# A change to a kernel

A Trainium2 kernel in raw Bass. Each change is traced through the code before it is run; then its result is given, and at the end why.

## The inputs

From the reference program:

~~~python
D_MODEL = 1024
BATCH = 1
SEQ = 256
DEPTH = 2
DEC_BATCH = 8
DEC_SEQ = 1
PAST_LEN = 2048
PAGE_SIZE = 128
N_LAYERS_A = (DEPTH + 1) // 2
N_LAYERS_B = DEPTH // 2
DN_HEADS = 8
DN_DK = 128
DN_DV = 128
DN_QK_W = DN_HEADS * DN_DK
DN_V_W = DN_HEADS * DN_DV
CONV_WIDTH = 4
CONV_CH = 2 * DN_QK_W + DN_V_W
CHUNK = 64
POOL_WINDOWS = (2, 4, 8, 16)
POOL_GROUPS = len(POOL_WINDOWS)
POOL_W = D_MODEL
POOL_GW = POOL_W // POOL_GROUPS
POOL_BUF = max(POOL_WINDOWS) - 1
N_MEM = 256
X_HEADS = 4
X_DH = 128
X_W = X_HEADS * X_DH
D_FF = 2816
N_EXPERTS = 8
TOP_K = 2
D_FF_EXPERT = 3584
A_IN_W = CONV_CH + DN_V_W + 2 * DN_HEADS + X_W
A_MIX_W = DN_V_W + X_W
B_IN_W = POOL_W + X_W
B_MIX_W = POOL_W + X_W
EPS = 1e-6
kernel_name = "hybrid_deltanet_pool_memxattn_decode_step"
_drawn_inputs = setup_inputs
def setup_inputs(seed: int = 0) -> dict:
    key = jax.random.key(seed)
    ks = iter(jax.random.split(key, 40))
    def nrm(shape, scale):
        return jax.random.normal(next(ks), shape, jnp.float32) * scale
    def gain(shape):
        return 1.0 + nrm(shape, 0.1)
    na, nb = N_LAYERS_A, N_LAYERS_B
    return {
        'x_prompt': nrm((BATCH, SEQ, D_MODEL), 1.0),
        'x_sample': nrm((DEC_BATCH, DEC_SEQ, D_MODEL), 1.0),
        'state_dn': nrm((na, DEC_BATCH, DN_HEADS, DN_DK, DN_DV), 0.1),
        'state_dn_conv': nrm((na, DEC_BATCH, CONV_WIDTH - 1, CONV_CH), 1.0),
        'state_pool': nrm((nb, DEC_BATCH, POOL_BUF, POOL_W), 1.0),
        'cache_mem_k': nrm((DEPTH, DEC_BATCH, N_MEM, X_HEADS, X_DH), 1.0),
        'cache_mem_v': nrm((DEPTH, DEC_BATCH, N_MEM, X_HEADS, X_DH), 1.0),
        'mem_prompt': nrm((BATCH, N_MEM, D_MODEL), 1.0),
        'a_norm1': gain((na, D_MODEL)),
        'a_w_in': nrm((na, D_MODEL, A_IN_W), D_MODEL ** -0.5),
        'a_conv_w': nrm((na, CONV_WIDTH, CONV_CH), CONV_WIDTH ** -0.5),
        'a_a_log': jnp.log(jax.random.uniform(next(ks), (na, DN_HEADS), jnp.float32, 1.0, 16.0)),
        'a_dt_bias': -4.0 + nrm((na, DN_HEADS), 0.5),
        'a_o_norm': gain((na, DN_DV)),
        'a_w_out': nrm((na, A_MIX_W, D_MODEL), A_MIX_W ** -0.5),
        'a_norm2': gain((na, D_MODEL)),
        'a_ffn_wi': nrm((na, D_MODEL, 2 * D_FF), D_MODEL ** -0.5),
        'a_ffn_wo': nrm((na, D_FF, D_MODEL), D_FF ** -0.5),
        'b_norm1': gain((nb, D_MODEL)),
        'b_w_in': nrm((nb, D_MODEL, B_IN_W), D_MODEL ** -0.5),
        'b_pool_w': nrm((nb, POOL_GROUPS, POOL_GW, POOL_GW), POOL_GW ** -0.5),
        'b_pool_scale': gain((nb, POOL_W)),
        'b_w_out': nrm((nb, B_MIX_W, D_MODEL), B_MIX_W ** -0.5),
        'b_norm2': gain((nb, D_MODEL)),
        'b_router': nrm((nb, D_MODEL, N_EXPERTS), D_MODEL ** -0.5),
        'b_moe_wi': nrm((nb, N_EXPERTS, D_MODEL, 2 * D_FF_EXPERT), D_MODEL ** -0.5),
        'b_moe_wo': nrm((nb, N_EXPERTS, D_FF_EXPERT, D_MODEL), D_FF_EXPERT ** -0.5),
        'm_norm': gain((DEPTH, D_MODEL)),
        'm_w_k': nrm((DEPTH, D_MODEL, X_W), D_MODEL ** -0.5),
        'm_w_v': nrm((DEPTH, D_MODEL, X_W), D_MODEL ** -0.5),
        'final_norm': gain((D_MODEL,)),
    }
def setup_inputs(seed=0):
    import zlib
    import numpy as np
    out = dict(_drawn_inputs(seed))
    spreads = {}
    factors = {}
    for name, (base, spread) in spreads.items():
        noise = np.random.default_rng([zlib.crc32(name.encode()), seed]).standard_normal(out[name].shape)
        drawn = base * np.exp(spread * noise) if base else spread * noise
        out[name] = __import__('jax').numpy.asarray(drawn.astype(out[name].dtype))
    for name, factor in factors.items():
        out[name] = (out[name] * factor).astype(out[name].dtype)
    return out
~~~

## The kernel

This version passes the check below. Parts that the changes do not touch are left out, as marked.

~~~python
from contextlib import ExitStack
import numpy as np
import concourse.bass as bass
from concourse import mybir
F32 = mybir.dt.float32
F32R = mybir.dt.float32r
I32 = mybir.dt.int32
ALU = mybir.AluOpType
ACT = mybir.ActivationFunctionType
AX = mybir.AxisListType.X
P = 128
D = 1024
KD = D // P
SEQ, NS = 256, 8
T = SEQ + NS
H = 8
NCH = SEQ // P
CW = 4
CT = 24
PRE = CW - 1 + SEQ + CW * NS
ACTW = PRE - (CW - 1)
S0 = SEQ + CW - 1
XH = 4
NM = 256
MT = NM // P
BH = NS * XH
DBH = NS * H
FF = 2816
FT = FF // P
E = 8
FE = 3584
FCN = FE // 512
KE = FE // P
C = P
ROUNDS = -(-T // C)
PW = 15
PCOL = PW + SEQ + (PW + 1) * NS
EPS = 1e-6
DCH = 2048
DRAW = 2
DSET = 2
ARENA = DRAW * DCH + DSET * 2 * DCH
WREG = 28672
PERX = 42
NUP, NDOWN = 28, 14
XCH = 2048
XRAW = 7
XSET = 3
assert PERX % XRAW == 0 and PERX % XSET == 0
TURNED = {4 * f + 10: f for f in range(FE // 512 - 1)} | {32: FE // 512 - 1}
NLVL = 7
KINDS = [("mkv", 8, 2048, True), ("a_in", 18, 2048, True), ("kc0", 4, 2048, False), ("vc0", 4, 2048, False),
# ... lines 53 to 55 left out
DENSE = [(kind, i) for kind, n, _, _ in KINDS for i in range(n)]
ND = len(DENSE)
AT = {c: n for n, c in enumerate(DENSE)}
WIDTH = {kind: w for kind, _, w, _ in KINDS}
SPLIT = {kind: x for kind, _, _, x in KINDS}
HALVED = [n for n, (kind, _) in enumerate(DENSE) if SPLIT[kind]]
TURN = {n: q for q, n in enumerate(HALVED)}
RUN = {n: ("mkv", "a_in").count(k) or 2 * ("a_out", "wi", "wo", "b_in").count(k) or 3 for n, (k, _) in enumerate(DENSE)}
CHUNKS = {"aout": "a_out", "wo": "wo", "bout": "b_out"}
CIDENT, CTRI, CSTRI, CNEG, CLVL = 0, P, 2 * P, 3 * P, 4 * P
CIOTA = CLVL + NLVL * P
CTIE = CIOTA + P
CINV = CTIE + E * E
CN = CINV + 4 * 16
GA1, GA2, GB1, GB2, GFIN, GM0, GM1, GPS = (8 * i for i in range(8))
GON = 64
GTAP = 65
GALOG = GTAP + CT * CW
GDT = GALOG + H
GN = GDT + H
def build(nc, ins, outs):
    ctx = ExitStack()
    with ctx:
        def sb(name, n, dt=F32):
            return ctx.enter_context(nc.sbuf_tensor(name, [P, n], dt))
        def sem(name):
            return ctx.enter_context(nc.semaphore(name))
# ... lines 83 to 87 left out
        epsc = sb("epsc", 1)
        pick = sb("pick", 31)
        small = sb("small", 840)
        nsteps_i = sb("nsteps_i", 1, I32)
# ... lines 92 to 95 left out
        def at(name, off, n, dt):
            return nc.alloc_sbuf_tensor_at(name, [P, n], dt, offset=base + 4 * off)
# ... lines 98 to 106 left out
        PP = [ctx.enter_context(nc.psum_tensor(f"PP{i}", [P, 1024], F32)) for i in range(4)]
        def bank(b):
            return PP[b // 2][:, (b % 2) * 512:(b % 2) * 512 + 512]
# ... lines 110 to 113 left out
        iota = consts[:, CIOTA:CIOTA + P]
        h = hbuf[:, :].rearrange("p (k t) -> p k t", k=KD)
        u = ubuf[:, :].rearrange("p (k t) -> p k t", k=KD)
        def cut(buf, at, n):
            return buf[:, at:at + n]
# ... lines 119 to 125 left out
        memh = [at(f"memh{i}", arena + 4096 * i, 2048, F32R) for i in range(2)]
        meml = [at(f"meml{i}", arena + 4096 * i + 2048, 2048, F32R) for i in range(2)]
# ... lines 128 to 135 left out
        GEN = 1056 + 3168 + 4 * 1024 + 648 + 8100
        gbase = (nc.sbuf_base + 63) // 64 * 64
        sb("activations", GEN + 32)
        def gat_(name, off, n, dt=F32):
            return nc.alloc_sbuf_tensor_at(name, [P, n], dt, offset=gbase + 4 * off)
# ... lines 141 to 151 left out
        SC = 8968
        SCN = GEN - SC
        memT = cut(gen, 1056, KD * NM).rearrange("p (k t) -> p k t", k=KD)
        sq = cut(gen, SC, KD * T)
        rt = cut(gen, SC + 2112, 264)
        rs = cut(gen, SC + 2376, 264)
        memn = [cut(gen, SC + 2640 + 2048 * i, 2048).rearrange("p (k t) -> p k t", k=KD) for i in range(2)]
# ... lines 159 to 170 left out
        DS = SC + 4096
# ... lines 172 to 196 left out
        disp = cut(gen, 13312, 384).rearrange("p (t c) -> p t c", t=3)
# ... lines 198 to 205 left out
        NSTX = (ROUNDS + 1) * E
        posx = cut(ring, tail + 608, NSTX * 3).rearrange("p (s t) -> p s t", t=3)
# ... lines 208 to 228 left out
        def s(name):
            if name not in names:
                names[name] = sem(name)
            return names[name]
        block = ctx.enter_context(nc.Block())
        def read_by(n):
            kind, i = DENSE[n]
            return {"mkv": ("mkv_mm", 2 * (i + 1)), "a_in": ("ain_mm", 2 * (i + 1)),
                    "kc0": ("cache_mm", i + 1), "vc0": ("cache_mm", i + 5),
                    "a_out": ("aout_mm", i + 1), "wi": ("wi_mm", i + 1), "wo": ("wo_mm", i + 1),
                    "b_in": ("bin_mm", 2 * (i + 1)), "pool": ("pm_mm", 8),
                    "kc1": ("cache_mm", i + 9), "vc1": ("cache_mm", i + 13), "b_out": ("bout_mm", i + 1)}[kind]
        def arrived(eng, n):
            eng.wait_ge(slot_loaded[n % DRAW], 16 * (n // DRAW + 1))
            return draw[n % DRAW][:, 0:WIDTH[DENSE[n][0]]]
        def halves(n):
            q, w = TURN[n], WIDTH[DENSE[n][0]]
            return dhi[q % DSET][:, 0:w], dlo[q % DSET][:, 0:w]
        def dense_high(a, n):
            x, q = arrived(a, n), TURN[n]
            if q >= DSET:
                name, count = read_by(HALVED[q - DSET])
                a.wait_ge(s(name), count)
            a.activation(halves(n)[0], x, ACT.Copy).then_inc(s("d_hi"), 1)
        def dense_low(v, n):
            v.wait_ge(s("d_hi"), TURN[n] + 1)
            high, low = halves(n)
            v.tensor_tensor(low, draw[n % DRAW][:, 0:WIDTH[DENSE[n][0]]], high.bitcast(F32), ALU.subtract)\
                .then_inc(s("d_lo"), 1)
        wi_e = ins["wi_e"].rearrange("e (k p) n -> e p k n", p=P)
        wo_e = ins["wo_e"].rearrange("e (k p) n -> e p k n", p=P)
        def expert_source(e, c):
            if c < NUP:
                col = (c // 2 % 2) * FE + (c // 4) * 512
                k = 4 * (c % 2)
                return wi_e[bass.ds(e, 1), :, k:k + 4, col:col + 512].rearrange("e p k n -> p (e k) n")
            k = 2 * (c - NUP)
            return wo_e[bass.ds(e, 1), :, k:k + 2, :].rearrange("e p k n -> p (e k) n")
        def as_chunk(buf, c):
            return buf.rearrange("p (k n) -> p k n", n=512 if c < NUP else D)
        def raw_of(c):
            return cut(raw, (c % XRAW) * XCH, XCH)
        def new_state(v, g):
            v.wait_ge(s("sd_outer"), g + 1)
            for x in range(4):
                sl = state[:, (4 * g + x) * P:(4 * g + x + 1) * P]
                ins_ = v.scalar_tensor_tensor(out=sl, in0=sl, scalar=sgb[:, 4 * g + x:4 * g + x + 1],
                                              in1=bank(2 + g % 2)[:, x * P:(x + 1) * P], op0=ALU.mult, op1=ALU.add)
            ins_.then_inc(s("state_new"), 1)
        @block.sync
        def _(sp):
# ... lines 280 to 299 left out
            def load(e, c, before):
                before()
                sp.dma_start(as_chunk(raw_of(c), c), expert_source(e, c)).then_inc(raw_loaded[c % XRAW], 16)
            def step(e, after, st):
                for c in range(XSET, PERX):
                    load(e, c, lambda: sp.wait_ge(s("w_lo"), st * PERX + (c - XRAW + 1)))
                for c in range(XSET):
                    load(after, c, lambda: sp.wait_ge(s("w_lo"), st * PERX + (PERX + c - XRAW + 1)))
            sp.wait_ge(s("wo_mm"), KD)
            for c in range(PERX + XSET):
                load(c // PERX, c % PERX, lambda: sp.wait_ge(s("w_lo"), c - XRAW + 1) if c >= XRAW else None)
            with sp.Fori(1, E - 1) as e:
                step(e, e + 1, e)
            step(E - 1, 0, E - 1)
            sp.wait_ge(s("steps_known"), 1)
            n_rounds = sp.value_load(nsteps_i[0:1, 0:1], min_val=1, max_val=ROUNDS)
            with sp.If(n_rounds > 1):
# ... lines 317 to 326 left out
        def _(pool):
            pool.memset(ones[:, :], 1.0).then_inc(s("ones_set"), 1)
            pool.memset(epsc[:, :], EPS).then_inc(s("ones_set"), 1)
            pool.memset(pick[:, 0:15], 0.0).then_inc(s("ones_set"), 1)
            pool.memset(pick[:, 16:31], 0.0).then_inc(s("ones_set"), 1)
            pool.memset(pick[:, 15:16], 1.0).then_inc(s("ones_set"), 1)
            def store(dst, src):
                pool.dma_start(dst, src).then_inc(s("outputs_stored"), 16)
            pool.wait_ge(s("mem_kv"), 16)
            for l in range(2):
# ... lines 337 to 360 left out
        def _(a):
            own = [0]
            def link(ins_):
                own[0] += 1
                ins_.then_inc(s("act_own"), 1)
                a.wait_ge(s("act_own"), own[0])
            def norm(i, src, n, ready, scale, eps_in=epsc, sqb=None, rtb=None):
                sqb = sq if sqb is None else sqb
                rtb = rt if rtb is None else rtb
                for k in range(KD):
                    ready(k)
                    a.activation(sqb[:, k * n:(k + 1) * n], src[:, k, :], ACT.Square).then_inc(s("norm_sq"), 1)
                a.wait_ge(s("norm_ss"), i + 1)
                a.activation(rtb[:, 0:n], bank(0)[:, 0:n], ACT.Sqrt, bias=epsc[:, 0:1], scale=scale)\
                    .then_inc(s("norm_rt"), 1)
            a.wait_ge(s("ones_set"), 2)
            a.wait_ge(s("gains_loaded"), 16)
            def high(dst, src, n, tiles, ready):
                for k in tiles:
                    ready(k)
                    a.activation(dst[:, k * n:(k + 1) * n], src[:, k, :], ACT.Copy).then_inc(s("m_hi"), 1)
            def next_high(n):
                q = TURN[n] + DSET
                if q < len(HALVED) and RUN[HALVED[q]] == RUN[n]:
                    dense_high(a, HALVED[q])
            norm(0, memT, NM, lambda k: a.wait_ge(s("mem_loaded"), 16), 1.0 / D)
            dense_high(a, 0)
            high(memh[0], memn[0], NM, range(KD), lambda k: a.wait_ge(s("norm_u"), k + 1))
            dense_high(a, 1)
            high(memh[1], memn[1], NM, range(KD), lambda k: a.wait_ge(s("norm_u"), KD + k + 1))
            for g in range(16):
                l, i = g // 8, g % 8
                a.wait_ge(s("mkv_mm"), g + 1)
                if i < 4:
                    a.activation(mk[l][:, i * NM:(i + 1) * NM], bank(i)[:, 0:NM], ACT.Copy).then_inc(s("mem_kv"), 1)
                else:
                    half, x = (i - 4) // 2, i % 2
                    a.activation(mv[l][:, x * 512 + half * 256:x * 512 + half * 256 + 256], bank(i)[:, 0:256], ACT.Copy)\
                        .then_inc(s("mem_kv"), 1)
                if g == 3:
                    for k in range(KD):
                        a.wait_ge(s("x_loaded"), 16)
                        a.activation(sq[:, k * T:(k + 1) * T], h[:, k, :], ACT.Square).then_inc(s("norm_sq"), 1)
                if g == 5:
                    a.wait_ge(s("norm_rs"), 1)
                    a.wait_ge(s("norm_ss"), 2)
                    a.activation(rt[:, 0:T], bank(0)[:, 0:T], ACT.Sqrt, bias=epsc[:, 0:1], scale=1.0 / D)\
                        .then_inc(s("norm_rt"), 1)
                if g == 9:
                    high(uh[0], u, T, range(KD), lambda k: a.wait_ge(s("norm_u"), 2 * KD + k + 1))
                if i % 2:
                    next_high(g // 2)
            a.wait_ge(s("ba_mm"), 1)
            a.wait_ge(s("gba_zero"), 1)
            a.activation(gba[:, 0:2, :], bank(1)[:, 0:32].rearrange("p (t c) -> p t c", t=2), ACT.Copy).then_inc(s("gba_out"), 1)
            a.activation(gba[0:NS, 2, :], bank(1)[0:NS, 32:48], ACT.Copy).then_inc(s("gba_out"), 1)
            a.wait_ge(s("gba_out"), 2)
            a.activation(gb, gba[:, :, 0:8], ACT.Exp, scale=-1.0).then_inc(s("gate_exp"), 1)
            a.activation(gea, gains[:, GALOG:GALOG + H], ACT.Exp).then_inc(s("gate_exp"), 1)
            a.wait_ge(s("gate_ax"), 1)
            link(a.activation(ge, gax, ACT.Exp, scale=-1.0))
            a.activation(gl, ge, ACT.Ln, bias=ones[:, 0:1]).then_inc(s("gate_exp"), 1)
            a.wait_ge(s("convbuf_loaded"), 16)
            smp = pre[:, :, CW - 1 + SEQ:PRE].rearrange("p m (b j) -> p m b j", j=CW)
# ... lines 425 to 427 left out
            def silu_of(m):
                a.wait_ge(s("conv_done"), m + 1)
                a.activation(act[:, m, :], act[:, m, :], ACT.Silu).then_inc(s("conv_silu"), 1)
            for t in range(36):
# ... lines 432 to 444 left out
                if 0 <= t - 9 < 2 * H:
                    a.wait_ge(s("conv_silu"), t - 8)
                    a.activation(sqq[:, (t - 9) * ACTW:(t - 8) * ACTW], act[:, t - 9, :], ACT.Square).then_inc(s("l2_sq"), 1)
            a.wait_ge(s("l2_mm"), 1)
            a.activation(l2root[0:2 * H, :], bank(4)[0:2 * H, 0:ACTW], ACT.Sqrt, bias=epsc[0:2 * H, 0:1]).then_inc(s("head_rt"), 1)
            a.wait_ge(s("coef_dif"), 1)
            for dst, src in ((ceG, cG), (ctail, cdl), (ceGl, cgt[:, 0:16]), (sgb[:, 0:64], sgt[:, 0:64])):
                a.activation(dst, src, ACT.Exp).then_inc(s("coef_exp"), 1)
            def attention(l, between=lambda: None):
                Pr = Pr_of[l]
                a.wait_ge(s("diag_zero"), 1)
# ... lines 456 to 484 left out
            for c in range(NCH):
                a.wait_ge(s("dl_neg"), c + 1)
                for x in range(H):
                    a.activation(DTb[:, x * P:(x + 1) * P], MLb[:, x * P:(x + 1) * P], ACT.Exp,
                                 bias=cnG[:, c * H + x:c * H + x + 1]).then_inc(s("dl_dt"), 1)
                a.activation(Xb, PP[0][:, :], ACT.Exp).then_inc(s("dl_eg"), 1)
                for lv in range(1, NLVL + 1):
# ... lines 492 to 511 left out
            for x in range(H):
                a.activation(sq[:, x * T:(x + 1) * T], cat[:, x, :], ACT.Square).then_inc(s("on_sq"), 1)
            a.wait_ge(s("on_mm"), 1)
            a.activation(rt[0:H, :], bank(0)[0:H, 0:T], ACT.Sqrt, bias=epsc[0:H, 0:1], scale=1.0 / P).then_inc(s("head_rt"), 1)
# ... lines 516 to 522 left out
            def residual_norm(i, name, last):
                for t in range(KD + 1):
                    if t < KD:
                        for n in last(t):
                            next_high(n)
                    if t:
                        a.wait_ge(s(f"{name}_h"), t)
                        a.activation(sq[:, (t - 1) * T:t * T], h[:, t - 1, :], ACT.Square).then_inc(s("norm_sq"), 1)
                a.wait_ge(s("norm_ss"), i + 1)
                a.activation(rt[:, 0:T], bank(0)[:, 0:T], ACT.Sqrt, bias=epsc[:, 0:1], scale=1.0 / D).then_inc(s("norm_rt"), 1)
# ... lines 533 to 558 left out
            def pooled():
                a.wait_ge(s("pm_mm"), 8)
                for t in range(8):
                    a.activation(cat[:, t, :], bank(t)[:, 0:T], ACT.Copy, scale=gains[:, GPS + t:GPS + t + 1])\
                        .then_inc(s("pm_cat"), 1)
# ... lines 564 to 570 left out
            for t in range(KD - DSET):
                next_high(AT["b_out", t])
            norm(4, h, T, lambda k: a.wait_ge(s("bout_h"), k + 1), 1.0 / D, sqb=fsq, rtb=frt)
            a.wait_ge(s("outputs_stored"), 32)
            def halve(c, st, again=0):
                a.wait_ge(raw_loaded[c % XRAW], st * (16 * PERX // XRAW) + (16 * (PERX // XRAW * again + c // XRAW + 1)))
                q = c + PERX * again - XSET
                if q >= 0:
                    name, n = ("up_mm", NUP) if q < NUP else ("down_mm", NDOWN)
                    a.wait_ge(s(name), st * n + ((q if q < NUP else q - NUP) + 1))
                a.activation(whi[c % XSET][:, :], raw_of(c), ACT.Copy).then_inc(s("w_hi"), 1)
# ... lines 582 to 594 left out
            def slots():
                a.activation(xsh[:, :], PP[1][:, :], ACT.Copy).then_inc(s("xs_hi"), 1)
            a.wait_ge(s("gat_mm"), 1)
            slots()
            a.wait_ge(s("steps_known"), 1)
            n_rounds = a.value_load(nsteps_i[0:1, 0:1], min_val=1, max_val=ROUNDS)
            with a.Fori(0, n_rounds * E) as st:
# ... lines 602 to 624 left out
        def _(v):
            own = [0]
            def link(ins_):
                own[0] += 1
                ins_.then_inc(s("dve_own"), 1)
                v.wait_ge(s("dve_own"), own[0])
            m_lo = [0]
            def low(dst, high_, src, n, k):
                m_lo[0] += 1
                v.wait_ge(s("m_hi"), m_lo[0])
                v.tensor_tensor(dst[:, k * n:(k + 1) * n], src[:, k, :], high_[:, k * n:(k + 1) * n].bitcast(F32), ALU.subtract)\
                    .then_inc(s("m_lo"), 1)
            def next_low(n):
                q = TURN[n] + DSET
                if q < len(HALVED) and RUN[HALVED[q]] == RUN[n]:
                    dense_low(v, HALVED[q])
            def norm(i, src, n, dsts, rtb=None, rsb=None, halves_=None):
                rtb = rt if rtb is None else rtb
                rsb = rs if rsb is None else rsb
                v.wait_ge(s("norm_rt"), i + 1)
                if i:
                    v.wait_ge(s("norm_u"), (i + 1) * KD)
                v.reciprocal(rsb[:, 0:n], rtb[:, 0:n]).then_inc(s("norm_rs"), 1)
                v.wait_ge(s("norm_rs"), i + 1)
                for dst, g in dsts:
                    for k in range(KD + 2):
                        if k < KD:
                            v.scalar_tensor_tensor(out=dst[:, k, :], in0=src[:, k, :], scalar=gains[:, g + k:g + k + 1],
                                                   in1=rsb[:, 0:n], op0=ALU.mult, op1=ALU.mult).then_inc(s("norm_u"), 1)
                        if k >= 2 and halves_:
                            low(halves_[1], halves_[0], dst, n, k - 2)
            v.memset(gba, 0.0).then_inc(s("gba_zero"), 1)
            v.wait_ge(s("gains_loaded"), 16)
            v.wait_ge(s("mem_loaded"), 16)
            norm(0, memT, NM, [(memn[0], GM0)])
            dense_low(v, 0)
            for k in range(KD):
                v.scalar_tensor_tensor(out=memn[1][:, k, :], in0=memT[:, k, :], scalar=gains[:, GM1 + k:GM1 + k + 1],
                                       in1=rs[:, 0:NM], op0=ALU.mult, op1=ALU.mult).then_inc(s("norm_u"), 1)
                low(meml[0], memh[0], memn[0], NM, k)
            dense_low(v, 1)
            for k in range(KD):
                low(meml[1], memh[1], memn[1], NM, k)
            for i in range(8):
                if i == 3:
                    v.wait_ge(s("consts_loaded"), 48)
                    v.wait_ge(s("x_loaded"), 16)
                    norm(1, h, T, [(u, GA1)])
                if i == 5:
                    for k in range(KD):
                        low(ul[0], uh[0], u, T, k)
                next_low(i)
            v.wait_ge(s("gba_out"), 2)
# ... lines 678 to 697 left out
            for c in range(18):
# ... lines 699 to 703 left out
                for j in range(CW):
                    for m in range(2 * g, 2 * g + 2):
# ... lines 706 to 708 left out
                        ins_ = v.tensor_scalar(act[:, m, :], pre[:, m, 0:ACTW], tap, None, ALU.mult) if j == 0 else \
                            v.scalar_tensor_tensor(out=act[:, m, :], in0=pre[:, m, j:j + ACTW], scalar=tap,
                                                   in1=act[:, m, :], op0=ALU.mult, op1=ALU.add)
                        ins_.then_inc(s("conv_tap") if j < CW - 1 else s("conv_done"), 1)
            cio = convio.rearrange("p (m c) -> p m c", m=CT)
            smp = pre[:, :, CW - 1 + SEQ:PRE].rearrange("p m (b j) -> p m b j", j=CW)
            v.tensor_copy(cio[:, :, 0:3], pre[:, :, SEQ:SEQ + 3]).then_inc(s("conv_state"), 1)
            for b in range(NS):
                ins_ = v.tensor_copy(cio[:, :, 3 + 3 * b:6 + 3 * b], smp[:, :, b, 1:CW])
            ins_.then_inc(s("conv_state"), 1)
            v.wait_ge(s("head_rt"), 1)
            v.reciprocal(l2inv[0:2 * H, :], l2root[0:2 * H, :]).then_inc(s("head_inv"), 1)
            def l2_scale():
                for x in range(2 * H):
                    v.wait_ge(s("l2_mm"), x + 2)
                    v.scalar_tensor_tensor(out=act[:, x, :], in0=act[:, x, :], scalar=P ** -0.5 if x < H else 1.0,
                                           in1=bank(4 + x % 4)[:, 0:ACTW], op0=ALU.mult, op1=ALU.mult).then_inc(s("l2_done"), 1)
# ... lines 726 to 735 left out
            v.tensor_tensor(cbeG, ceG, gbp, ALU.mult).then_inc(s("coef_beg"), 1)
            def attention(l, between=lambda: None):
                Pr = Pr_of[l]
                for t in range(2):
# ... lines 740 to 757 left out
            def per_head(c, coef):
                return coef[:, c * H:(c + 1) * H].unsqueeze(2).to_broadcast([P, H, P])
            def heads(b):
                return b.rearrange("p (m c) -> p m c", m=H)
            for c in range(NCH):
# ... lines 763 to 804 left out
                else:
                    v.wait_ge(s("S_done"), 1)
                    v.wait_ge(s("dl_o"), c + 1)
                    link(v.tensor_tensor(heads(Sb), heads(Sb), per_head(c, ceGl), ALU.mult))
                    v.tensor_tensor(Sb, Sb, PP[3][:, :], ALU.add).then_inc(s("S_done"), 1)
            def cols64(m0):
                return act[:, m0:m0 + H, S0:S0 + CW * (NS - 1) + 1:CW].rearrange("p x b -> p b x")
            def as_bx(b):
                return b.rearrange("p (b x) -> p b x", x=H)
# ... lines 814 to 836 left out
            for g in range(16):
# ... lines 838 to 845 left out
                if g == 2:
                    v.wait_ge(s("head_rt"), 2)
                    v.reciprocal(rs[0:H, :], rt[0:H, :]).then_inc(s("head_inv"), 1)
                if g < H:
                    v.wait_ge(s("on_sq"), g + 1)
# ... lines 851 to 855 left out
                    v.wait_ge(s("on_mm"), x + 2)
                    v.tensor_tensor(cat[:, x, :], cat[:, x, :], bank(4 + x % 4)[:, 0:T], ALU.mult).then_inc(s("on_done"), 1)
            new_state(v, 15)
            dense_low(v, AT["a_out", 0])
            v.wait_ge(s("S_stored"), 16)
            for k in range(H, H + XH):
                low(catl[0], cath[0], cat, T, k)
            for k in range(H):
                low(catl[0], cath[0], cat, T, k)
            dense_low(v, AT["a_out", 1])
            def residual(name, chunks):
                for t in range(KD):
                    v.wait_ge(s(f"{name}_mm"), chunks * (t + 1))
                    v.tensor_tensor(h[:, t, :], h[:, t, :], bank(t)[:, 0:T], ALU.add).then_inc(s(f"{name}_h"), 1)
                    for i in range(chunks):
                        next_low(AT[CHUNKS[name], chunks * t + i])
            residual("aout", 1)
            norm(2, h, T, [(u, GA2)], halves_=(uh[1], ul[1]))
            for f in range(FT):
                v.wait_ge(s("wi_sil"), f + 1)
                if f >= 2:
                    v.wait_ge(s("hid_hi"), f - 1)
                    v.wait_ge(s("hid_lo"), f - 1)
                v.tensor_tensor(hidf[f % 2], sil[f % 2], bank(2 * (f % 4) + 1)[:, 0:T], ALU.mult).then_inc(s("wi_prod"), 1)
                next_low(AT["wi", f])
                v.wait_ge(s("hid_hi"), f + 1)
                sl = slice(f * T, (f + 1) * T)
                v.tensor_tensor(hidl[:, sl], hidf[f % 2], hidh[:, sl].bitcast(F32), ALU.subtract).then_inc(s("hid_lo"), 1)
# ... lines 884 to 890 left out
            for b in range(NS):
                ins_ = v.tensor_copy(psv[:, :, b, 0:PW], pbv[:, :, b, :])
            ins_.then_inc(s("pin_zero"), 1)
            for i in range(6):
                next_low(AT["b_in", i])
# ... lines 896 to 898 left out
            def pooling():
# ... lines 900 to 902 left out
                for b in range(NS):
                    ins_ = v.tensor_copy(pstv[:, :, PW + PW * b:PW + PW * (b + 1)], psv[:, :, b, 1:PW + 1])
                ins_.then_inc(s("pool_state"), 1)
                src = pin
                for g in range(4):
# ... lines 908 to 927 left out
                    ins_ = v.tensor_tensor(pd[:, m0:m0 + 2, 0:16], fx, u[:, m0:m0 + 2, 0:16], ALU.subtract)
                    ins_.then_inc(s("pool_d"), 1)
                    v.wait_ge(s("pool_d"), g + 1)
            attention(1, pooling)
# ... lines 932 to 937 left out
            def halve(c, want):
                v.wait_ge(s("w_hi"), want)
                v.tensor_tensor(wlo[c % XSET][:, :], raw_of(c), whi[c % XSET][:, :].bitcast(F32), ALU.subtract)\
                    .then_inc(s("w_lo"), 1)
# ... lines 942 to 955 left out
            link(v.tensor_tensor(o1, o1, o2, ALU.add))
            link(v.reduce_sum(rank.rearrange("p (t e) -> p t e", t=3), o1, AX))
            v.tensor_tensor(rr[1].rearrange("p (t e) -> p t e", t=3), lg, mx[:, 0:3].unsqueeze(2).to_broadcast([P, 3, E]),
                            ALU.subtract)
            v.tensor_scalar(sel, rank, 1.5, None, ALU.is_lt).then_inc(s("rt_sub"), 1)
            v.wait_ge(s("rt_sub"), 1)
            v.wait_ge(s("rt_exp"), 1)
            link(v.tensor_tensor(gat, rr[1], sel, ALU.mult))
            link(v.reduce_sum(mx[:, 0:3], gat.rearrange("p (t e) -> p t e", t=3), AX))
            link(v.reciprocal(mx[:, 0:3], mx[:, 0:3]))
            link(v.tensor_tensor(gat.rearrange("p (t e) -> p t e", t=3), gat.rearrange("p (t e) -> p t e", t=3),
                                 mx[:, 0:3].unsqueeze(2).to_broadcast([P, 3, E]), ALU.mult))
            v.wait_ge(s("pos_mm"), 1)
            link(v.tensor_copy(pos, bank(0)[:, 0:24]))
            link(v.tensor_copy(cnt8[:, 0:8], bank(0)[:, 24:32]))
            link(v.tensor_scalar(rr[6], sel, 1e4, -1e4, ALU.mult, ALU.add))
            link(v.tensor_tensor(pos, pos, rr[6], ALU.add))
            for r in range(ROUNDS + 1):
                v.tensor_scalar(posx[:, r * E:(r + 1) * E, :].rearrange("p e t -> p t e"),
                                pos.rearrange("p (t e) -> p t e", t=3), -float(r * C), None, ALU.add)
                link(v.tensor_copy(gatex[:, r * E:(r + 1) * E, :].rearrange("p e t -> p t e"),
                                   gat.rearrange("p (t e) -> p t e", t=3)))
            link(v.reduce_max(cnt8[:, 8:9], cnt8[:, 0:8], AX))
            link(v.memset(cnt8[:, 9:10], 1.0))
            for r in range(1, ROUNDS):
                link(v.scalar_tensor_tensor(out=cnt8[:, 9:10], in0=cnt8[:, 8:9], scalar=float(r * C), in1=cnt8[:, 9:10],
                                            op0=ALU.is_gt, op1=ALU.add))
            v.tensor_copy(nsteps_i[:, :], cnt8[:, 9:10]).then_inc(s("steps_known"), 1)
            def dispatch(dst, at):
                for t in range(3):
                    n = P if t < 2 else NS
                    v.tensor_scalar(dst[0:n, t, :], iota[0:n, :], posx[0:n, at, t:t + 1] if isinstance(at, int) else
                                    posx[0:n, bass.ds(at, 1), t:t + 1].rearrange("p a b -> p (a b)"), None, ALU.is_equal)\
                        .then_inc(s("disp"), 1)
            def slots(want):
                v.wait_ge(s("xs_hi"), want)
                v.tensor_tensor(xsl[:, :], PP[1][:, :], xsh[:, :].bitcast(F32), ALU.subtract).then_inc(s("xs_lo"), 1)
            v.wait_ge(s("steps_known"), 1)
            dispatch(disp, 0)
            v.memset(comb, 0.0).then_inc(s("comb_out"), 1)
            v.memset(yslot, 0.0).then_inc(s("y_out"), 1)
            slots(1)
            n_rounds = v.value_load(nsteps_i[0:1, 0:1], min_val=1, max_val=ROUNDS)
            def add_back(before):
                for t in range(KD):
                    v.wait_ge(s("cmb_mm"), before + (t + 1))
                    v.tensor_tensor(h[:, t, :], h[:, t, :], bank(2 + t % 4)[:, 0:T], ALU.add).then_inc(s("comb_h"), 1)
            with v.Fori(0, n_rounds * E) as st:
                v.wait_ge(s("disp"), st * 3 + 3)
                for t in range(3):
                    n = P if t < 2 else NS
                    v.tensor_scalar(dispg[0:n, t, :], disp[0:n, t, :],
                                    gatex[0:n, bass.ds(st, 1), t:t + 1].rearrange("p a b -> p (a b)"), None, ALU.mult)\
                        .then_inc(s("dispg"), 1)
                v.wait_ge(s("gat_mm"), st + 1)
# ... lines 1011 to 1040 left out
        def _(t_):
            pe = t_
            def norm(i, n, sqb=None):
                sqb = sq if sqb is None else sqb
                pe.wait_ge(s("ones_set"), 1)
                for k in range(KD):
                    pe.wait_ge(s("norm_sq"), KD * i + k + 1)
                    mm = pe.matmul(bank(0)[:, 0:n], ones[:, :], sqb[:, k * n:(k + 1) * n], start=(k == 0), stop=(k == KD - 1))
                mm.then_inc(s("norm_ss"), 1)
            def split_product(out, lhs, rhs, first, last):
                for i, (l, r) in enumerate(((0, 0), (0, 1), (1, 0))):
                    mm = pe.matmul(out, lhs[l], rhs[r], start=first and i == 0, stop=last and i == 2)
                return mm
            def weights(n, nk):
                pe.wait_ge(s("d_lo"), TURN[n] + 1)
                return [x.rearrange("p (k c) -> p k c", k=nk) for x in halves(n)]
            def tile(out, w, col, moving, n, ks, first=True, last=True, ready=None):
                for i, (kw, km) in enumerate(ks):
                    if ready is not None:
                        pe.wait_ge(s("m_lo"), ready(i))
                    mm = split_product(out, [x[:, kw, col:col + P] for x in w],
                                       [x[:, km * n:(km + 1) * n] for x in moving],
                                       first and i == 0, last and i == len(ks) - 1)
                return mm
            norm(0, NM)
            pe.wait_ge(s("norm_rt"), 1)
            square = [(k, k) for k in range(KD)]
            for g in range(16):
                l, i = g // 8, g % 8
                w = weights(g // 2, KD)
                if g == 5:
                    pe.wait_ge(s("mem_kv"), 1)
                    norm(1, T)
                if g == 8:
                    pe.wait_ge(s("norm_rt"), 2)
                if g >= 8:
                    pe.wait_ge(s("mem_kv"), g - 7)
                if i == 0:
                    pe.wait_ge(s("m_lo"), KD * (l + 1))
                if i < 4:
                    mm = tile(bank(i)[:, 0:NM], w, (i % 2) * P, (memh[l], meml[l]), NM, square)
                else:
                    x = i % 2
                    for k in range(KD):
                        mm = split_product(bank(i)[:, 0:256], [y[:, k * NM + x * P:k * NM + (x + 1) * P] for y in (memh[l], meml[l])],
                                           [y[:, k, :] for y in w], k == 0, k == KD - 1)
                mm.then_inc(s("mkv_mm"), 1)
            pe.wait_ge(s("mem_kv"), 16)
            pe.wait_ge(s("consts_loaded"), 48)
            pe.wait_ge(s("norm_u"), 3 * KD)
            wb = wba[:, :].rearrange("p (k c) -> p k c", k=KD)
            for t in range(3):
                n = P if t < 2 else NS
# ... lines 1094 to 1097 left out
            pe.wait_ge(s("gba_out"), 2)
            pe.wait_ge(s("m_lo"), 3 * KD)
            for t in range(36):
                w = weights(AT["a_in", t // 2], KD)
                if t >= 8:
                    pe.wait_ge(s("ain_out"), t - 7)
                tile(bank(t % 8)[:, 0:T], w, (t % 2) * P, (uh[0], ul[0]), T, square).then_inc(s("ain_mm"), 1)
            pe.wait_ge(s("ain_out"), 36)
            pe.wait_ge(s("l2_sq"), 2 * H)
# ... lines 1107 to 1117 left out
            def row_to_all(out, rows, x, n):
                return pe.matmul(out, ident[0:n, x:x + 1].to_broadcast([n, P]), rows[0:n, :], start=True, stop=True)
            def l2_rows():
                pe.wait_ge(s("head_inv"), 1)
                pe.wait_ge(s("coef_dif"), 1)
                for x in range(2 * H):
                    if x >= 4:
                        pe.wait_ge(s("l2_done"), x - 3)
                    row_to_all(bank(4 + x % 4)[:, 0:ACTW], l2inv, x, 2 * H).then_inc(s("l2_mm"), 1)
                pe.wait_ge(s("l2_done"), 2 * H)
            def attention(l, between=lambda: None):
                Pr = Pr_of[l]
                for t in range(2):
# ... lines 1131 to 1172 left out
            for c in range(NCH):
# ... lines 1174 to 1228 left out
                R = vtok
                if c:
# ... lines 1231 to 1235 left out
                    R = Xb
# ... lines 1237 to 1332 left out
            def pooled():
                pe.wait_ge(s("att_exp"), 9 + 2 * XH)
                w = arrived(pe, AT["pool", 0]).rearrange("p (g k c) -> p g k c", g=4, k=2)
                for t in range(8):
                    pe.wait_ge(s("pool_d"), t // 2 + 1)
                    for k in range(2):
                        mm = pe.matmul(bank(t)[:, 0:T], w[:, t // 2, k, (t % 2) * P:(t % 2 + 1) * P],
                                       pd[:, (t // 2) * 2 + k, :], start=(k == 0), stop=(k == 1))
                    mm.then_inc(s("pm_mm"), 1)
                pe.wait_ge(s("pm_cat"), 8)
# ... lines 1343 to 1378 left out
            def gather():
                for k in range(KD):
                    for t in range(3):
                        n = P if t < 2 else NS
                        mm = pe.matmul(PP[1][:, k * C:(k + 1) * C], xtok[0:n, t, k * P:(k + 1) * P], disp[0:n, t, :],
                                       start=(t == 0), stop=(t == 2))
                mm.then_inc(s("gat_mm"), 1)
# ... lines 1386 to 1390 left out
            def combine(before, tiles):
                for t in tiles:
                    if t >= 4:
                        pe.wait_ge(s("comb_h"), before + (t - 3))
                    pe.matmul(bank(2 + t % 4)[:, 0:T], yslot[:, t * P:(t + 1) * P], comb, start=True, stop=True)\
                        .then_inc(s("cmb_mm"), 1)
            with pe.Fori(0, n_rounds * E) as st:
                def up(c):
                    f, g = c // 4, c // 2 % 2
                    pe.wait_ge(s("w_lo"), st * PERX + (c + 1))
                    w = [as_chunk(x[c % XSET][:, :], c) for x in (whi, wlo)]
                    for k in range(4):
                        kk = (c % 2) * 4 + k
                        mm = split_product(bank(2 * (f % 2) + g), [x[:, kk * C:(kk + 1) * C] for x in (xsh, xsl)],
                                           [x[:, k, :] for x in w], kk == 0, kk == KD - 1)
                    mm.then_inc(s("up_mm"), 1)
                def turn(f):
                    pe.wait_ge(s("up_h"), st * FCN + (f + 1))
                    if f >= 2:
                        pe.wait_ge(s("ht_lo"), st * FCN + (f - 1))
                    for x in range(4):
                        mm = pe.transpose(bank(4 + f % 2)[:, x * C:(x + 1) * C], hslot[f % 2][:, x * P:(x + 1) * P], ident)
                    mm.then_inc(s("ht_mm"), 1)
# ... lines 1414 to 1457 left out
def kernel(**inputs):
# ... lines 1459 to 1461 left out
    def fm(x):
        t, d = x.shape
        return x.T.reshape(d // P, P, t).transpose(1, 0, 2).reshape(P, -1)
    def tiles(w, per):
        k, n = w.shape
        return w.reshape(k // P, P, n // per, per).transpose(2, 1, 0, 3).reshape(n // per, P, -1)
    def col(g):
        return g.reshape(-1, P).T
    def rows(g):
        return np.broadcast_to(g.reshape(1, -1), (P, g.size))
# ... lines 1472 to 1478 left out
    J, I = i[:, None], i[None, :]
# ... lines 1480 to 1519 left out
    for name, a in arrays.items():
        a = np.ascontiguousarray(a)
        sent[f"in_{name}"] = a
        ins[name] = nc.dram_tensor(f"in_{name}", a.shape, F32, kind="ExternalInput").ap()
    outs = {n: nc.dram_tensor(f"out_{n}", sh, F32, kind="ExternalOutput").ap() for n, sh in shapes.items()}
# ... lines 1525 to 1528 left out
    S = o["S"].reshape(P, H, P).transpose(1, 0, 2)[None, None]
# ... lines 1530 to 1538 left out
~~~

## The check

Each version is built for the chip and then run in the instruction-level simulator with its race detector on. The run must end, and the outputs must be finite and agree with the reference within bounds. A version can fail by a data race, a semaphore race, a deadlock, NaN or inf, wrong values, a read of memory that it has not written, or a refusal by the build. The simulator fills memory that was never written with NaN and refuses most reads of bytes that still belong to an earlier tile.

## Change 1, to the kernel above

~~~diff
--- before.py
+++ after.py
@@ -383,8 +383,14 @@
                 q = TURN[n] + DSET
                 if q < len(HALVED) and RUN[HALVED[q]] == RUN[n]:
                     dense_high(a, HALVED[q])
-            norm(0, memT, NM, lambda k: a.wait_ge(s("mem_loaded"), 16), 1.0 / D)
+            def root(i, n):
+                a.wait_ge(s("norm_ss"), i + 1)
+                a.activation(rt[:, 0:n], bank(0)[:, 0:n], ACT.Sqrt, bias=epsc[:, 0:1], scale=1.0 / D).then_inc(s("norm_rt"), 1)
+            for k in range(KD):
+                a.wait_ge(s("mem_loaded"), 16)
+                a.activation(sq[:, k * NM:(k + 1) * NM], memT[:, k, :], ACT.Square).then_inc(s("norm_sq"), 1)
             dense_high(a, 0)
+            root(0, NM)
             high(memh[0], memn[0], NM, range(KD), lambda k: a.wait_ge(s("norm_u"), k + 1))
             dense_high(a, 1)
             high(memh[1], memn[1], NM, range(KD), lambda k: a.wait_ge(s("norm_u"), KD + k + 1))
@@ -403,9 +409,7 @@
                         a.activation(sq[:, k * T:(k + 1) * T], h[:, k, :], ACT.Square).then_inc(s("norm_sq"), 1)
                 if g == 5:
                     a.wait_ge(s("norm_rs"), 1)
-                    a.wait_ge(s("norm_ss"), 2)
-                    a.activation(rt[:, 0:T], bank(0)[:, 0:T], ACT.Sqrt, bias=epsc[:, 0:1], scale=1.0 / D)\
-                        .then_inc(s("norm_rt"), 1)
+                    root(1, T)
                 if g == 9:
                     high(uh[0], u, T, range(KD), lambda k: a.wait_ge(s("norm_u"), 2 * KD + k + 1))
                 if i % 2:
@@ -656,13 +660,14 @@
             v.memset(gba, 0.0).then_inc(s("gba_zero"), 1)
             v.wait_ge(s("gains_loaded"), 16)
             v.wait_ge(s("mem_loaded"), 16)
+            dense_low(v, 0)
             norm(0, memT, NM, [(memn[0], GM0)])
-            dense_low(v, 0)
+            for k in range(KD):
+                low(meml[0], memh[0], memn[0], NM, k)
+            dense_low(v, 1)
             for k in range(KD):
                 v.scalar_tensor_tensor(out=memn[1][:, k, :], in0=memT[:, k, :], scalar=gains[:, GM1 + k:GM1 + k + 1],
                                        in1=rs[:, 0:NM], op0=ALU.mult, op1=ALU.mult).then_inc(s("norm_u"), 1)
-                low(meml[0], memh[0], memn[0], NM, k)
-            dense_low(v, 1)
             for k in range(KD):
                 low(meml[1], memh[1], memn[1], NM, k)
             for i in range(8):
@@ -865,10 +870,11 @@
             dense_low(v, AT["a_out", 1])
             def residual(name, chunks):
                 for t in range(KD):
+                    for n in range(chunks * t, chunks * (t + 1) - 1):
+                        next_low(AT[CHUNKS[name], n])
                     v.wait_ge(s(f"{name}_mm"), chunks * (t + 1))
                     v.tensor_tensor(h[:, t, :], h[:, t, :], bank(t)[:, 0:T], ALU.add).then_inc(s(f"{name}_h"), 1)
-                    for i in range(chunks):
-                        next_low(AT[CHUNKS[name], chunks * t + i])
+                    next_low(AT[CHUNKS[name], chunks * (t + 1) - 1])
             residual("aout", 1)
             norm(2, h, T, [(u, GA2)], halves_=(uh[1], ul[1]))
             for f in range(FT):
@@ -965,14 +971,23 @@
             link(v.reciprocal(mx[:, 0:3], mx[:, 0:3]))
             link(v.tensor_tensor(gat.rearrange("p (t e) -> p t e", t=3), gat.rearrange("p (t e) -> p t e", t=3),
                                  mx[:, 0:3].unsqueeze(2).to_broadcast([P, 3, E]), ALU.mult))
+            def dispatch(dst, at):
+                for t in range(3):
+                    n = P if t < 2 else NS
+                    v.tensor_scalar(dst[0:n, t, :], iota[0:n, :], posx[0:n, at, t:t + 1] if isinstance(at, int) else
+                                    posx[0:n, bass.ds(at, 1), t:t + 1].rearrange("p a b -> p (a b)"), None, ALU.is_equal)\
+                        .then_inc(s("disp"), 1)
             v.wait_ge(s("pos_mm"), 1)
             link(v.tensor_copy(pos, bank(0)[:, 0:24]))
             link(v.tensor_copy(cnt8[:, 0:8], bank(0)[:, 24:32]))
             link(v.tensor_scalar(rr[6], sel, 1e4, -1e4, ALU.mult, ALU.add))
             link(v.tensor_tensor(pos, pos, rr[6], ALU.add))
             for r in range(ROUNDS + 1):
-                v.tensor_scalar(posx[:, r * E:(r + 1) * E, :].rearrange("p e t -> p t e"),
-                                pos.rearrange("p (t e) -> p t e", t=3), -float(r * C), None, ALU.add)
+                ins_ = v.tensor_scalar(posx[:, r * E:(r + 1) * E, :].rearrange("p e t -> p t e"),
+                                       pos.rearrange("p (t e) -> p t e", t=3), -float(r * C), None, ALU.add)
+                if r == 0:
+                    link(ins_)
+                    dispatch(disp, 0)
                 link(v.tensor_copy(gatex[:, r * E:(r + 1) * E, :].rearrange("p e t -> p t e"),
                                    gat.rearrange("p (t e) -> p t e", t=3)))
             link(v.reduce_max(cnt8[:, 8:9], cnt8[:, 0:8], AX))
@@ -981,17 +996,9 @@
                 link(v.scalar_tensor_tensor(out=cnt8[:, 9:10], in0=cnt8[:, 8:9], scalar=float(r * C), in1=cnt8[:, 9:10],
                                             op0=ALU.is_gt, op1=ALU.add))
             v.tensor_copy(nsteps_i[:, :], cnt8[:, 9:10]).then_inc(s("steps_known"), 1)
-            def dispatch(dst, at):
-                for t in range(3):
-                    n = P if t < 2 else NS
-                    v.tensor_scalar(dst[0:n, t, :], iota[0:n, :], posx[0:n, at, t:t + 1] if isinstance(at, int) else
-                                    posx[0:n, bass.ds(at, 1), t:t + 1].rearrange("p a b -> p (a b)"), None, ALU.is_equal)\
-                        .then_inc(s("disp"), 1)
             def slots(want):
                 v.wait_ge(s("xs_hi"), want)
                 v.tensor_tensor(xsl[:, :], PP[1][:, :], xsh[:, :].bitcast(F32), ALU.subtract).then_inc(s("xs_lo"), 1)
-            v.wait_ge(s("steps_known"), 1)
-            dispatch(disp, 0)
             v.memset(comb, 0.0).then_inc(s("comb_out"), 1)
             v.memset(yslot, 0.0).then_inc(s("y_out"), 1)
             slots(1)
@@ -1075,10 +1082,11 @@
                     pe.wait_ge(s("norm_rt"), 2)
                 if g >= 8:
                     pe.wait_ge(s("mem_kv"), g - 7)
-                if i == 0:
-                    pe.wait_ge(s("m_lo"), KD * (l + 1))
+                if g == 8:
+                    pe.wait_ge(s("m_lo"), 2 * KD)
                 if i < 4:
-                    mm = tile(bank(i)[:, 0:NM], w, (i % 2) * P, (memh[l], meml[l]), NM, square)
+                    mm = tile(bank(i)[:, 0:NM], w, (i % 2) * P, (memh[l], meml[l]), NM, square,
+                              ready=(lambda k: k + 1) if g == 0 else None)
                 else:
                     x = i % 2
                     for k in range(KD):
~~~

### Trace

1. The hunks, in order.
- H1 (ScalarE): `norm(0, memT, ...)` becomes 8 inline Squares into `sq`, then `dense_high(a, 0)`, then `root(0, NM)`. Touches `sq`, `rt`, bank 0, `norm_sq`, `norm_ss`, `norm_rt`, `d_hi`.
- H2 (ScalarE): the g == 5 Sqrt becomes `root(1, T)`.
- H3 (VectorE): `dense_low(v, 0)` moves before `norm(0)`. The lows of `meml[0]` and `dense_low(v, 1)` move before the `memn[1]` writes. Touches `m_hi`, `m_lo`, `norm_u`, `d_hi`, `d_lo`.
- H4 (VectorE `residual`): the first chunks−1 `next_low` calls of each t move before the `_mm` wait.
- H5, H6 (VectorE): `dispatch(disp, 0)` moves into r == 0 behind a new `link`. `v.wait_ge(s("steps_known"), 1)` is removed. Touches `posx`, `disp`, `nsteps_i`, `dve_own`.
- H7 (TensorE): the `m_lo` wait at g == 0 becomes per-k, and the g == 8 wait is kept at 16.

2. H1, H2. The Squares have the operands and increments of `norm` with `sqb = sq`. `root(1, T)` waits `norm_ss >= 2` and matches the removed lines. `dense_high(a, 0)` has `TURN = 0 < DSET`, so it waits only on `slot_loaded[0] >= 16`. It writes `dhi[0]` and shares nothing with `rt` or bank 0. `root(0)` keeps `norm_ss >= 1`, and TensorE keeps `pe.wait_ge(s("norm_rt"), 1)` before it rewrites bank 0. These two hunks change no count.

3. H3, can the new order form a cycle? ScalarE runs: Squares, d_hi=1, root(0), high(memh[0]) waiting `norm_u` 1..8, `dense_high(a, 1)` (q=1, no `read_by` wait, d_hi=2), high(memh[1]) waiting `norm_u` 9..16. VectorE runs: wait d_hi 1, wait norm_rt 1, norm_u 1..8, lows waiting m_hi 1..8, wait d_hi 2, norm_u 9..16, lows waiting m_hi 9..16. Each ScalarE wait on `norm_u` is met by VectorE work whose own waits on ScalarE come earlier in ScalarE's list. d_hi=2 needs only norm_u 8 and the chunk-1 load into slot 1, and every wait is reachable.

4. H3, data. `low(meml[0], ..., k)` reads `memn[0][:, k]`, written by VectorE. It waits `m_hi >= k+1`, which ScalarE raises only after `norm_u >= k+1`, so the read follows the write. `rs` is read by the `memn[1]` writes after `v.wait_ge(s("norm_rs"), 1)`. `sq` spans SC..SC+2112, `rt` starts at +2112, `rs` at +2376, `memn[0]` at +2640 and `memn[1]` at +4688: all disjoint. The `m_lo` increments keep their meaning: 1..8 are `meml[0]` and 9..16 are `meml[1]`.

5. H7. At g=0, `tile` waits `m_lo >= 1` before k=0, `>= 4` before k=3 and `>= 8` before k=7. Block k of `memh[0]` precedes m_hi k+1, which precedes the low, so both halves are written. For g=1..7 the sequencer has already passed `m_lo >= 8`. The old i == 0 wait at g=8 was `KD*2 = 16`, equal to the new one. Other VectorE work between lows increments `d_lo` or `norm_u`, not `m_lo`, so each value has one meaning.

6. H4, chunks = 1 ("aout"): `range(t, t)` is empty and the last line gives `next_low(AT[.., t])`, identical to before. For chunks = c > 1, at t=0 the calls n=0..c−2 run before `wait _mm >= c`. `next_low(0)` waits for the `d_hi` of chunk 2. `dense_high` raises it after `read_by` of chunk 0, `wo_mm >= 1`, which of the weight chunks needs only chunk 0, whose lows were done earlier. In the old order with c=2, `wo_mm >= 2` needed chunks 0 and 1, and the moved low still needs only `wo_mm >= 1`. At t=1, n=c needs `_mm >= c+1`, and the low of chunk c came from `next_low(c−2)` at t=0.

7. H4 against ScalarE's `residual_norm`. There `next_high` for `last(t)` precedes the wait `name_h >= t`. At t=0 ScalarE needs no `_h`. At t=1 it issues the highs, then waits `_h >= 1`, already raised. At t=2 it reaches the highs after `_h >= 1`, and VectorE at t=2 has raised `_h = 2`. So the highs VectorE needs at t depend only on `_h >= t−1`. The write of `dlo[q % 2]` stays behind `d_hi`, hence behind TensorE's read of chunk q−2. The other callers and their values of `chunks` are left out.

8. H5, `posx` read. `dispatch(disp, 0)` reads `posx[0:n, 0, t]` as a pointer scalar. The r=0 `tensor_scalar` writes `posx[:, 0:8, :]`. The Trainium skill, "VectorE: DVE Perf Modes", warns that a same-engine read-after-write needs a semaphore, and the new `link(ins_)` supplies it. The `dve_own` counter is a Python count outside any `Fori`, so the extra link stays consistent. `iota` was loaded under `consts_loaded`.

9. H5, `disp` write. Is the write now early enough to hit live bytes? `disp` is `cut(gen, 13312, 384)`. It still follows `v.wait_ge(s("pos_mm"), 1)` and four links. Between the new and old positions lie only VectorE instructions on `posx`, `gatex`, `cnt8` and `nsteps_i`, with waits on `dve_own` and `steps_known`, all VectorE's own increments. No cross-engine wait is skipped, and `posx` lives in `ring`. The definitions of `gatex`, `gat`, `pos` and `cnt8` are left out. `disp` counts 1..3 are unchanged, and `gather()` starting earlier depends on TensorE waits that are left out.

10. H6, the removed wait. The writer is `v.tensor_copy(nsteps_i[:, :], cnt8[:, 9:10]).then_inc(s("steps_known"), 1)`. The reader is `n_rounds = v.value_load(nsteps_i[0:1, 0:1], ...)`. SyncE and ScalarE each keep `wait_ge(s("steps_known"), 1)` before their own load. VectorE's only such wait went out with the `dispatch` block. Does anything else order the two?

11. Between them stand two memsets, which wait on nothing, and `slots(1)`, which waits `xs_hi >= 1`. `xs_hi` comes from ScalarE's `slots()`, run after `a.wait_ge(s("gat_mm"), 1)` and before `a.wait_ge(s("steps_known"), 1)`. `gat_mm` comes from `gather()`, which reads `disp`. Before the change, `disp` 1..3 followed the `steps_known` wait, so this chain carried the order too. Now `disp` is raised at r=0, before the `nsteps_i` write is issued, so `xs_hi` says nothing about it.

12. Does queue order close it? `value_load` reads SBUF into a register for the loop bound. The Trainium skill, "PSUM — Partial Sum Buffer", states that the sequencer waits only for earlier instructions to be dispatched, not completed, and that completion is signalled only by an increment on the producing instruction. That increment is `steps_known`, and VectorE no longer waits on it. No link follows the copy. The memsets write `comb` and `yslot`, also formerly behind that wait, but every earlier VectorE instruction except the copy is linked. The write and the load of `nsteps_i` are left with no ordering edge in the printed lines.

13. Weighing. H1–H4 and H7 close on kept waits, and the moved `posx` read closes on `link(ins_)`. The missing edge on `nsteps_i` exists on every schedule. In practice the `xs_hi` wait probably lets the copy land first, so wrong values or a hang are unlikely to come first. The race detector should report the unordered write and read of `nsteps_i` on VectorE. A pass remains possible if the first `gather()` sits behind a `steps_known` wait in TensorE's omitted lines 1386 to 1390.

Verdict before the run: it fails with a data race (chance of passing: 35 in 100).

### Result

The version failed with a data race.

~~~text
RaceCondition: Single-core race (core 0)
READ(nsteps_i) without proper synchronization with prior op WRITE(nsteps_i) which is DVE instruction #682, but this READ is only synchronized with DVE instructions through #681.
Prior Instruction I-4099 : DVE TensorCopy wait:S[dve_own]>=67 out=[dt.int32@nsteps_i_set:[[1, 128], [1, 1]]] in=[dt.float32@ring_49_set+27433:[[28672, 128], [1, 1]]]  update:S[steps_known]++1
Current Instruction I-4105 : DVE TensorLoad out=[R[DVE_tmp_load_nsteps_i_4104]] in=[dt.int32@nsteps_i_set:[[1, 1], [1, 1]]] 
~~~

## Trying a fix

Steps 10 to 12 found this: the message's DVE instruction #682 is the `tensor_copy` into `nsteps_i`, and the TensorLoad is VectorE's `value_load`, synchronized only through #681. A repair must put back VectorE's `steps_known` wait, placed directly before that load.

~~~diff
--- before.py
+++ after.py
@@ -1003,4 +1003,5 @@
             v.memset(yslot, 0.0).then_inc(s("y_out"), 1)
             slots(1)
+            v.wait_ge(s("steps_known"), 1)
             n_rounds = v.value_load(nsteps_i[0:1, 0:1], min_val=1, max_val=ROUNDS)
             def add_back(before):
~~~

The wait counts the increment carried by the copy itself, so the load follows the completed write. `steps_known` has one increment, issued earlier on the same queue, so no cycle arises. The early `dispatch(disp, 0)` stays. The remaining risk is a second race hidden behind the first: the two memsets and `slots(1)` now run before the wait, and `comb` or `yslot` may overlap bytes that the copy or omitted readers use. That risk is small, since the linked instructions precede them. Chance of passing: 87 in 100.

The patched version passed the check.

The run confirms that the restored wait cures the reported race; the patched version was not run on a chip. The wait adds only the order that the load needs. It takes back one deleted line, at a later place, and the early dispatch, both memsets and `slots(1)` stay ahead of it. The "must" before the run is too strong: the same wait placed anywhere between the copy and the load would order them too, though directly after the copy it would also hold the memsets. That placement was not run. No hunk was tested alone.

## Why change 1 failed

The message shows the rule: a `value_load` must be synchronized with the instruction that wrote its bytes, also when the same engine wrote them; there a wait or an explicit drain does it. Before the change, the wait in front of `dispatch(disp, 0)` protected this load too.

Harm on a chip is not settled (not run). The Trainium skill, "VectorE: DVE Perf Modes", reports that one intervening VectorE op removed the stale read between compute ops, and three intervene here. A stale `n_rounds` could give VectorE a loop count different from the other engines'.

The trace in hindsight. Steps 10 to 12 decided it, naming the pair that the message reports.

Step 12 is false in "every earlier VectorE instruction except the copy is linked". The three `dispatch` instructions and the `posx` writes for r = 1..3 carry no `link`. A later `dve_own` wait covers them, as "through #681" shows. Step 12 also overstates the page it cites with "only": that page accepts an increment on a drain instruction as a completion signal too.

The failing run settles step 13's doubt: no `steps_known` wait on TensorE orders the first `gather()`. The patched version keeps every other hunk, so the checker accepts the orders of steps 2 to 9 taken together.

Several steps rested on left-out lines: steps 6 and 7 (`chunks`, `last`), step 8 (the load of `iota`), step 9 (the layout near `disp`) and step 11 (`gather()` waiting on `disp`).

To carry over. When a block is moved and the wait in front of it is deleted, list every later access that the wait also covered, including a `value_load` of bytes that the same engine just wrote. Check that each is still ordered behind the instruction it depends on, for example by that instruction's own increment, for a compute instruction also by the increment of a later compute instruction in the same engine's queue, as `dve_own` did here for the `posx` writes, or by an increment on a later drain instruction there, by a chain of waits that starts from such an increment, or, on the same engine, by an explicit drain.
